# A change to a kernel

A Trainium2 kernel in raw Bass for eight cores. Each change is traced through the code before it is run; then its result is given, and at the end why.

## The inputs

From the reference program:

~~~python
D_MODEL = 1024
BATCH = 1
SEQ = 1024
DEPTH = 2
N_MIXERS = 4
HEAD_DIM = 64
N_HEADS = D_MODEL // HEAD_DIM
D_FF = 4 * D_MODEL
Q_BLOCK = 128
ROPE_THETA = 500000.0
ROT_DIM = HEAD_DIM // 4
RMS_EPS = 1e-6
NEG_INF = -1e30
FORCE_SCORE = 1e9
POOL_WINDOWS = (2, 4, 8, 16)
POOL_GROUP = D_MODEL // len(POOL_WINDOWS)
CONV_WIDTH = 3
NSA_KV_HEADS = 4
NSA_GROUP = N_HEADS // NSA_KV_HEADS
CMP_BLOCK = 32
CMP_STRIDE = 16
SLC_BLOCK = 64
SLC_TOPK = 16
WIN = 512
CMP_HIDDEN = 256
kernel_name = "hybrid_fox_pool_conv_nsa_trunk"
~~~

The reference program's inputs, by name, type and shape, before any split over the cores:

~~~text
x: float32 [1, 1024, 1024]
positions: int32 [1024]
l0_norm_mix: float32 [1024]
l0_fox_w_qkv: float32 [1024, 3072]
l0_fox_w_f: float32 [1024, 16]
l0_fox_b_f: float32 [16]
l0_fox_w_o: float32 [1024, 1024]
l0_norm_mlp: float32 [1024]
l0_mlp_w1: float32 [1024, 4096]
l0_mlp_w2: float32 [4096, 1024]
l1_norm_mix: float32 [1024]
l1_pool_w: float32 [4, 256, 256]
l1_pool_scale: float32 [1024]
l1_norm_mlp: float32 [1024]
l1_mlp_w1: float32 [1024, 4096]
l1_mlp_w2: float32 [4096, 1024]
l2_norm_mix: float32 [1024]
l2_conv_w_in: float32 [1024, 3072]
l2_conv_w: float32 [3, 1024]
l2_conv_w_out: float32 [1024, 1024]
l2_norm_mlp: float32 [1024]
l2_mlp_w1: float32 [1024, 4096]
l2_mlp_w2: float32 [4096, 1024]
l3_norm_mix: float32 [1024]
l3_nsa_w_in: float32 [1024, 2608]
l3_nsa_cmp_pe_k: float32 [32, 64]
l3_nsa_cmp_w1_k: float32 [2048, 256]
l3_nsa_cmp_w2_k: float32 [256, 64]
l3_nsa_cmp_pe_v: float32 [32, 64]
l3_nsa_cmp_w1_v: float32 [2048, 256]
l3_nsa_cmp_w2_v: float32 [256, 64]
l3_nsa_w_o: float32 [1024, 1024]
l3_norm_mlp: float32 [1024]
l3_mlp_w1: float32 [1024, 4096]
l3_mlp_w2: float32 [4096, 1024]
final_norm: float32 [1024]
~~~

## The kernel

This version passes the check below. Parts that the changes do not touch are left out, as marked.

~~~python
from contextlib import ExitStack
import numpy as np
import concourse.bass as bass
from concourse import mybir
F32 = mybir.dt.float32
F32R = mybir.dt.float32r
ACT = mybir.ActivationFunctionType
ALU = mybir.AluOpType
CORES = 8
T = 1024
D = 1024
P = 128
KD = D // P
HEADS = 16
HD = 64
PAIRS = HEADS // 2
FF = 4096
NF = FF // P
WINDOWS = (2, 4, 8, 16)
HALO = max(WINDOWS)
OWN = T // CORES
QN = OWN + HALO
Q2 = 2 * QN
FIRST_Q = T - QN
NT = T // P
HALF = 512
VQ = 256
VG = VQ + HEADS
V0_ORDER = (4, 5, 6, 7, 0, 1, 2, 3)
X_PIECES = [(0, HALF, HALF + 2 * P), (0, HALF + 2 * P, T), (0, 0, HALF)] + [(k, 0, T) for k in range(1, KD)]
FIRST_PIECES = len(X_PIECES) - KD + 1
SCALE = HD ** -0.5
EPS = 1e-6
NEG = -1e30
KB = 1024
ARENA = 206 * KB
RING_A, RING_B = 4, 16
SQ_BUFS = 3
SPLIT_AHEAD = 14
STAT_AT = 14
O_EARLY = 2
O_AHEAD = 5
O_LAST = 4
GROUP = HALF // P
GROUPS = NF // GROUP
FIRST_GROUPS = 3
KPAIRS = KD // 2
POOL_AT = 6
POOL_EARLY = 1
POOL_BEFORE_STAT = 2
WINDOWS_AHEAD = 5
FIRST_LIMIT = 8
FIRST_AHEAD = 2
UP1_AHEAD = 15
TAIL_AHEAD = 8
def unit_order():
    order = [("k", 0), ("q", 0)]
    for p in range(PAIRS - 1):
        order += [("q", p + 1), ("k", p + 1)]
        if p in (2, 4):
            order += [("v", p // 2, 0), ("v", p // 2, 1)]
    order += [("v", 3, 0), ("v", 3, 1)]
    order += [("o", j) for j in range(KD)]
# ... lines 64 to 76 left out
UNITS = unit_order()
U = {name: n for n, name in enumerate(UNITS)}
FIRST_B = U["o", 0]
UP1_ORDER = [name for name in UNITS if name[0] == "up1"]
def build(nc, weights, w_vg, x_t, x_own, b_f, gains, pool_scale, key_cols, mask, tri_in, ident_in, band_in, band_halo_in,
          gain_out, out):
    ctx = ExitStack()
    with ctx:
        def sem(name):
            return ctx.enter_context(nc.semaphore(name))
        base = (nc.sbuf_base + 31) // 32 * 32
        ctx.enter_context(nc.sbuf_tensor("arena", [P, ARENA // 4], F32))
        def at(name, shape, dt, off):
            return nc.alloc_sbuf_tensor_at(name, shape, dt, offset=base + off)
        ident = at("ident", [P, P], F32, 0)
# ... lines 92 to 102 left out
        pool_rstd = at("pool_rstd", [P, 2], F32, 6784)
        band_halo = at("window_band_halo", [HALO, len(WINDOWS) * HALO], F32, 6848)
        xr = at("residual", [P, KD * QN], F32, 7 * KB)
        sq_r = at("residual_squares", [P, KD * QN], F32, 7 * KB + 4608)
        GT = NT * HEADS
# ... lines 108 to 111 left out
        XG = 16 * KB
        xg = at("x_gain_parts", [P, 2 * KD * T], F32R, XG)
        VK = 80 * KB
# ... lines 115 to 120 left out
        RA = 112 * KB
        LP = 144 * KB
# ... lines 123 to 131 left out
        OT = 180 * KB
        o_t = at("attn_out_parts", [P, PAIRS * Q2], F32R, OT)
        HT = 189 * KB
        q_hi = [at(f"q_hi{i}", [P, Q2], F32R, HT + 1152 * i) for i in range(2)]
        q_lo = [at(f"q_lo{i}", [P, Q2], F32R, HT + 2304 + 1152 * i) for i in range(2)]
        SC = HT + 4608
# ... lines 138 to 141 left out
        row_inv = at("row_inv", [P, QN], F32, SC + 7488)
        o_f32 = at("attn_out_f32", [P, QN], F32, SC + 8064)
        q_half = at("q_half", [P, QN], F32, SC + 8640)
        q_f32 = at("q_f32", [P, QN], F32, SC + 9216)
        diag = at("rstd_diagonals", [P, 2 * P], F32, SC)
        h_t = at("h_parts", [P, KD * Q2], F32R, HT)
        g_t = at("pool_in_parts", [P, KD * Q2], F32R, OT)
        hid = at("hidden_parts", [P, NF * Q2], F32R, LP)
        z_hi, z_lo = (at(n, [P, D], F32R, HT + 4 * KB * i) for i, n in enumerate(("pool_z_hi", "pool_z_lo")))
        m_t = at("mlp1_in_parts", [P, KD * 2 * OWN], F32R, LP)
        band_hi, band_lo = (at(n, [P, len(WINDOWS) * OWN], F32R, LP + 8 * KB + 2 * KB * i) for i, n in enumerate(
            ("window_band_hi", "window_band_lo")))
        band_halo_hi, band_halo_lo = (at(n, [HALO, len(WINDOWS) * HALO], F32R, LP + 12 * KB + 256 * i) for i, n in enumerate(
            ("window_band_halo_hi", "window_band_halo_lo")))
        hid1 = [at(f"hidden_parts_1_{i}", [P, GROUP * 2 * OWN], F32R, LP + 18 * KB + 4 * KB * i) for i in range(3)]
        gain_row = at("gain_row", [P, D], F32, LP + 32 * KB)
        hid_nat = [at(f"hidden_nat{i}", [P, HALF], F32, OT + 2 * KB * i) for i in range(3)]
        x_nat = at("x_nat", [P, D], F32, HT)
        y_nat = at("y_nat", [P, D], F32, HT + 4 * KB)
        S2 = 198 * KB
        half_sb = [at(f"half_sb{i}", [P, 2 * QN], F32, S2 + 1152 * i) for i in range(2)]
        act_sb = [at(f"act_sb{i}", [P, 2 * QN], F32, S2 + 2304 + 1152 * i) for i in range(3)]
        both_sb = at("down_halves", [P, 2 * QN], F32, S2)
        z_halo = [[at(f"pool_z_halo{g}_{part}", [HALO, 2 * P], F32R, off) for part, off in enumerate(offs)] for g, offs in enumerate(
            ((S2 + 1152, S2 + 2176), (S2 + 3200, S2 + 4224), (S2 + 6400, HT + 8 * KB), (1536, 2560)))]
        y_sq = at("y_squares", [P, HALF], F32, S2)
        st_row = at("rstd_own_row", [P, QN], F32, S2 + 5760)
        st_ms = at("own_mean_square", [P, QN], F32, 1536)
        def ring_slot(n, off):
            return (at(f"w_raw{n}", [P, 1024], F32, off), at(f"w_lo{n}", [P, 1024], F32R, off),
                    at(f"w_hi{n}", [P, 1024], F32R, off + 4 * KB))
        ring_a = [ring_slot(f"a{i}", RA + 8 * KB * i) for i in range(RING_A)]
        a_places = [RA + 8 * KB * ((FIRST_B + i + RING_A - 1) % RING_A) for i in range(RING_A)]
        b_places = a_places[0:2] + [VK + 24 * KB, VK + 16 * KB] + a_places[2:4] + [XG + 8 * KB * i for i in range(8)]
        b_places += [VK, VK + 8 * KB]
        ring_b = [ring_slot(f"b{i}", off) for i, off in enumerate(b_places)]
        def slot_of(u):
            return ring_a[(u + RING_A - 1) % RING_A] if u < FIRST_B else ring_b[(u - FIRST_B) % RING_B]
        ps = ctx.enter_context(nc.psum_tensor("acc", [P, 8 * HALF], F32))
        def bank(b, n=HALF):
            return ps[:, b * HALF:b * HALF + n]
# ... lines 183 to 203 left out
        max_step, max_done, sub_done, exp_done = sem("max_step"), sem("max_done"), sem("sub_done"), sem("exp_done")
        p_hi_done, p_lo_done = sem("p_hi_done"), sem("p_lo_done")
        sum_step, sum_full, sum_packed, inv_done = sem("sum_step"), sem("sum_full"), sem("sum_packed"), sem("inv_done")
        pv_full, o_done, o_hi_done, o_lo_done = sem("pv_full"), sem("o_done"), sem("o_hi_done"), sem("o_lo_done")
        o_full, dn0_full, z_full = sem("o_full"), sem("dn0_full"), sem("z_full")
        x1_step, x2_step, x3_done = sem("x1_step"), sem("x2_step"), sem("x3_done")
        h_hi, h_lo, g_hi, g_lo, m_hi, m_lo = (sem(n) for n in ("h_hi", "h_lo", "g_hi", "g_lo", "m_hi", "m_lo"))
        sq1_step, sq2_done, sq2_added, sq3_done = (sem(n) for n in ("sq1_step", "sq2_done", "sq2_added", "sq3_done"))
        o_stat, dn0_stat, pool_stat = sem("o_stat"), sem("dn0_stat"), sem("pool_stat")
        inv1_step, inv3_step = sem("inv1_step"), sem("inv3_step")
        up_full, up_half, up_sum, up_relu, up_sq, hid_hi, hid_lo = (sem(n) for n in (
            "up_full", "up_half", "up_sum", "up_relu", "up_sq", "hid_hi", "hid_lo"))
        z_hi_done, z_lo_done, band_hi_done, band_lo_done, pooled = (sem(n) for n in (
            "z_hi_done", "z_lo_done", "band_hi_done", "band_lo_done", "pooled"))
        nat_full, nat_done = sem("nat_full"), sem("nat_done")
        relu1, sq1, turned, hid1_hi, hid1_lo = (sem(n) for n in ("relu1", "relu1_squared", "turned", "hid1_hi", "hid1_lo"))
        dn_full, y_sum, ss_done, fin_step, fin_rt = (sem(n) for n in ("dn_full", "y_sum", "ss_done", "fin_step", "fin_rt"))
        y_gain, y_done = sem("y_gain"), [sem(f"y_done{i}") for i in range(2)]
        y_out = [sem(f"y_out{i}") for i in range(2)]
        block = ctx.enter_context(nc.Block())
        proj = [("v", 0, t) for t in V0_ORDER] + [("k", 0, 0), ("q", 0), ("k", 0, 1)]
        for p in range(PAIRS - 1):
            proj += [("k", p + 1, 0), ("q", p + 1), ("k", p + 1, 1)]
            if p in (2, 4):
                proj += [("v", p // 2, t) for t in range(NT)]
        proj += [("v", 3, t) for t in range(NT)]
        PROJ = {name: n for n, name in enumerate(proj)}
        K1_BANK = 3
        LAST_V_BANKS = (4, 5, 0, 1, 2, 3, 4, 5)
# ... lines 233 to 240 left out
        def proj_bank(n):
            return proj_banks[n]
        PV_BANKS = [6] * (PAIRS - 1) + [4]
        O_BANKS, DN0_BANKS = tuple(range(KD)), (6, 7)
        O_STAT_BANK, DN0_STAT_BANKS, POOL_STAT_BANK = 7, (4, 5), 5
        def z_psum(g):
            return bank(g)[:, 0:2 * P], bank(g)[0:HALO, 2 * P:4 * P]
        def pooled_psum(j):
            return bank(4 + j % 4, P)
        BAND_HALVES = [slice(i * 2 * OWN, (i + 1) * 2 * OWN) for i in range(2)]
        SS = VG + 16
        def xr_cols(j, first=0):
            return slice(j * QN + first, (j + 1) * QN)
        def tokens3(a, n, j0, j1, c0, c1):
            return a[:, :].rearrange("p (k n) -> p k n", n=n)[:, j0:j1, c0:c1]
        def up_banks(i):
            v = ps[:, 2 * (i % 3) * HALF:(2 * (i % 3) + 2) * HALF].rearrange("p (b n) -> p b n", n=HALF)
            return v[:, :, 0:QN], v[:, :, QN:Q2]
# ... lines 259 to 268 left out
            if what == "dn0":
                parts = NF // KD - 1
                return (dn0_used, parts * name[1] + name[2] + 1) if name[2] < parts else (dn0_full, name[1] + 1)
            if what == "pool":
                return z_full, 2 * name[1] + 2
            if what == "up1":
                return up1_used, UP1_ORDER.index(name) + 1
            return dn1_used, name[1] + 1
        def split_limits():
            limits = {}
            for j in range(KD):
                limits["o", j] = U["o", 0] + min(O_AHEAD + j, KD + O_LAST)
                limits["dn0", j] = U["dn0", j, 0] + NF // KD + SPLIT_AHEAD - 3
            limits["dn0", KD - 1] = limits["dn0", KD - 2]
            for j in range(KD):
                limits["pool", j] = limits["dn0", KD - 1] + max(0, j - WINDOWS_AHEAD + 1)
            for i in range(NF // 2):
                limits["up0", i, 0] = U["up0", 2 * i] + min(5 + i, SPLIT_AHEAD)
                limits["up0", i, 1] = U["up0", 2 * i] + 1 + min(5 + i, SPLIT_AHEAD)
            limits["first"] = U["up1", FIRST_GROUPS - 1, KPAIRS - 1] + FIRST_LIMIT
            limits["up1", FIRST_GROUPS - 1] = limits["first"] + FIRST_AHEAD
            for c in range(FIRST_GROUPS, GROUPS):
                limits["up1", c] = U["up1", c, KPAIRS - 1] + 1 + UP1_AHEAD
            limits["up1", GROUPS - 1] = U["dn1", (GROUPS - FIRST_GROUPS - 1) * GROUP] + TAIL_AHEAD
            for c in range(GROUPS - FIRST_GROUPS, GROUPS):
# ... lines 294 to 296 left out
        LIMIT = split_limits()
        @block.sync
        def _(sp):
            def load_unit(u):
# ... lines 301 to 306 left out
                else:
# ... lines 308 to 314 left out
                    elif b < RING_B - 2:
                        sp.wait_ge(proj_full, len(proj))
                    elif b < RING_B:
                        sp.wait_ge(pv_full, PAIRS)
# ... lines 319 to 336 left out
            sp.dma_start(band[:, :], band_in).then_inc(band_s, 16)
            sp.dma_start(band_halo[:, :], band_halo_in).then_inc(band_halo_s, 16)
            for u in range(1, RING_A):
                load_unit(u)
            sp.wait_ge(ncol_done, 1)
            sp.dma_start(xr[:, :], x_own).then_inc(xr_s, 16)
            for u in range(4, len(UNITS)):
                load_unit(u)
                if u == U["up1", FIRST_GROUPS, 0]:
                    sp.wait_ge(dn0_full, KD)
                    sp.dma_start(gain_row[:, :], gain_out.to_broadcast([P, D])).then_inc(gout_s, 16)
            for i in range(2):
# ... lines 349 to 353 left out
        def _(gp):
            gp.memset(ones[:, :], 1.0).then_inc(consts_ready, 1)
            for i in range(2):
                gp.memset(q_hi[i][:, :].bitcast(F32), 0.0).then_inc(q_zeroed, 1)
                gp.memset(q_lo[i][:, :].bitcast(F32), 0.0).then_inc(q_zeroed, 1)
            gp.memset(gate_e[:, 0:HEADS], 0.0).then_inc(e_zeroed, 1)
            for p in range(PAIRS):
                gp.wait_ge(max_step, 3 * p + 3)
                gp.partition_all_reduce(max_all[:, :], max_tmp[p % 2][:, 0:Q2], P, bass.bass_isa.ReduceOp.max).then_inc(max_done, 1)
            n = KD * QN
            gp.wait_ge(x1_step, 2 * KD)
            gp.wait_ge(up_full, 4)
            gp.tensor_tensor(sq_r[:, :], xr[:, :], xr[:, :], ALU.mult).then_inc(sq1_step, 1)
            for step in range(3):
                n //= 2
                gp.wait_ge(sq1_step, step + 1)
                gp.tensor_tensor(sq_r[:, 0:n], sq_r[:, 0:n], sq_r[:, n:2 * n], ALU.add).then_inc(sq1_step, 1)
            for j in range(1, KD - 1):
                if j == 1:
                    gp.wait_ge(sq2_done, 1)
                else:
                    gp.wait_ge(sq2_added, j - 1)
                gp.wait_ge(sq2_done, j + 1)
                gp.tensor_tensor(sq_r[:, 0:QN], sq_r[:, 0:QN], sq_r[:, j * QN:(j + 1) * QN], ALU.add).then_inc(sq2_added, 1)
        def split_wait(eng, u):
            if u < FIRST_B:
                eng.wait_ge(w_in_a[(u + RING_A - 1) % RING_A], 16 * (u // RING_A + 1))
            else:
                b = u - FIRST_B
                eng.wait_ge(w_in_b[b % RING_B], 16 * (b // RING_B + 1))
        @block.scalar
        def _(act):
            split_at = [0]
            def split_until(n):
                for u in range(split_at[0], min(n, len(UNITS))):
                    raw, _, hi = slot_of(u)
                    split_wait(act, u)
                    act.activation(hi[:, :], raw[:, :], ACT.Copy).then_inc(w_hi, 1)
                    split_at[0] = u + 1
            def root(i, n, ms, rt):
                act.wait_ge(ms_done, i + 1)
                act.activation(rt[:, 0:n], ms[:, 0:n], ACT.Sqrt).then_inc(rt_done, 1)
            def v_part(q, t):
                n = PROJ["v", q, t]
                act.wait_ge(proj_full, n + 1)
                if q == 0:
                    act.wait_ge(gate_step, 1)
                elif t == 0:
                    act.wait_ge(pv_full, 2 * q)
                act.activation(v_hi[:, t * VQ:(t + 1) * VQ], bank(proj_bank(n), VQ), ACT.Copy,
                               scale=rstd_col[:, t:t + 1]).then_inc(v_hi_done, 1)
            def k_part(p, c):
                n = PROJ["k", p, c]
                act.wait_ge(proj_full, n + 1)
                act.activation(k_hi[:, c * HALF:(c + 1) * HALF], bank(proj_bank(n)), ACT.Copy).then_inc(k_hi_done, 1)
            def q_parts(p):
                n = PROJ["q", p]
                act.wait_ge(proj_full, n + 1)
                if p:
                    act.wait_ge(q_step, 2 * p - 1)
                act.activation(q_half[:, :], ps[:, proj_bank(n) * HALF + QN:proj_bank(n) * HALF + Q2], ACT.Copy).then_inc(q_half_done, 1)
                act.wait_ge(q_step, 2 * p + 2)
                if p == 0:
                    act.wait_ge(q_zeroed, 4)
                for half in range(2):
                    r = slice(half * HD, (half + 1) * HD)
                    act.activation(q_hi[p % 2][r, half * QN:(half + 1) * QN], q_f32[r, :], ACT.Copy).then_inc(q_hi_done, 1)
            act.wait_ge(consts_ready, 1)
            act.activation(fin[:, 6:7], ones[:, 0:1], ACT.Sqrt).then_inc(consts_ready, 1)
            act.wait_ge(gains_s, 16)
            for n, (k, c0, c1) in enumerate(X_PIECES):
                act.wait_ge(x_in[n], 16)
                act.activation(xg[:, k * T + c0:k * T + c1], x_stage[k][:, c0:c1], ACT.Copy, scale=gain_sb[:, k:k + 1]).then_inc(xg_hi, 1)
                if n == 0 or k:
                    c = slice(k * VG, (k + 1) * VG)
                    act.wait_ge(vg_in[k], 16)
                    act.activation(vg_hi[:, c], vg_raw[:, c], ACT.Copy).then_inc(vg_hi_done, 1)
                if n < FIRST_PIECES - 1:
                    continue
# ... lines 433 to 437 left out
            act.wait_ge(ident_s, 16)
            act.activation(mask_r[:, :], mask_f32[:, :], ACT.Copy).then_inc(consts_ready, 1)
            act.activation(ident_r[:, :], ident[:, :], ACT.Copy).then_inc(consts_ready, 1)
            root(0, NT, tok_stat[:, 0:NT], tok_stat[:, NT:2 * NT])
            for t in V0_ORDER:
# ... lines 443 to 446 left out
            act.wait_ge(gate_act, 1)
            act.activation(gate_l[:, :], gate_l[:, :], ACT.Exp, scale=-1.0).then_inc(gate_act, 1)
            act.wait_ge(gate_act, 2)
            act.activation(gate_l[:, :], gate_l[:, :], ACT.Ln, bias=1.0).then_inc(gate_act, 1)
            act.wait_ge(row_full, 1)
            act.activation(rstd_row[:, :], bank(6)[:, 2 * P - QN:2 * P], ACT.Copy).then_inc(row_done, 1)
            k_part(0, 0)
            q_parts(0)
            split_until(4)
            k_part(0, 1)
            for p in range(PAIRS):
# ... lines 458 to 462 left out
                for t in range(NT):
                    s = NT * p + t
                    act.wait_ge(s_full, s + 1)
                    for half in range(2):
                        c0 = (s % 4) * HALF + half * QN
                        act.activation(lg[:, t * Q2 + half * QN:t * Q2 + (half + 1) * QN], ps[:, c0:c0 + QN], ACT.Identity,
                                       bias=ncol[:, t * HEADS + 2 * p + half:t * HEADS + 2 * p + half + 1],
                                       scale=key_scale[:, t:t + 1]).then_inc(s_used, 1)
                def pack_sums(pair):
                    act.wait_ge(sum_full, pair + 1)
                    if pair:
                        act.wait_ge(inv_done, pair)
                    for half in range(2):
                        r = slice(half * HD, (half + 1) * HD)
                        act.activation(sum_own[r, :], bank(7)[r, half * QN:(half + 1) * QN], ACT.Copy).then_inc(sum_packed, 1)
                def attn_out(pair):
                    act.wait_ge(o_done, 2 * pair + 2)
                    act.activation(o_t[:, pair * Q2:pair * Q2 + QN], o_f32[:, :], ACT.Copy).then_inc(o_hi_done, 1)
                def probs(h):
                    act.wait_ge(sub_done, 2 * p + h + 1)
                    c = slice(h * NT * Q2 // 2, (h + 1) * NT * Q2 // 2)
                    act.activation(lg[:, c], lg[:, c], ACT.Exp).then_inc(exp_done, 1)
                def prob_part(h):
                    c = slice(h * NT * Q2 // 2, (h + 1) * NT * Q2 // 2)
                    act.wait_ge(exp_done, 2 * p + h + 1)
                    act.activation(p_hi[p % 2][:, c], lg[:, c], ACT.Copy).then_inc(p_hi_done, 1)
                if p < PAIRS - 1:
                    if p >= 2:
# ... lines 491 to 524 left out
            for j in range(KD):
                split_until(LIMIT["o", j])
                act.wait_ge(x1_step, 2 * j + 2)
                act.activation(h_t[:, j * Q2:j * Q2 + QN], xr[:, xr_cols(j)], ACT.Copy, scale=gain_sb[:, KD + j:KD + j + 1]).then_inc(h_hi, 1)
            def hid_part(i):
                act.wait_ge(up_sq, i + 1)
                act.activation(tokens3(hid, Q2, 2 * i, 2 * i + 2, 0, QN), act_sb[i % 3][:, :].rearrange("p (b n) -> p b n", n=QN),
                               ACT.Copy).then_inc(hid_hi, 1)
            act.activation(fin[:, 6:7], ones[:, 0:1], ACT.Sqrt).then_inc(consts_ready, 1)
            for i in range(NF // 2):
                a = act_sb[i % 3]
                act.wait_ge(up_full, i + 1)
                if i >= 2:
                    act.wait_ge(up_sum, i - 1)
                act.activation(half_sb[i % 2][:, :].rearrange("p (b n) -> p b n", n=QN), up_banks(i)[1], ACT.Copy).then_inc(up_half, 1)
                if i:
                    hid_part(i - 1)
                split_until(LIMIT["up0", i, 0])
                act.wait_ge(up_sum, i + 1)
                act.activation(a[:, :], a[:, :], ACT.Relu).then_inc(up_relu, 1)
                split_until(LIMIT["up0", i, 1])
                act.wait_ge(up_relu, i + 1)
                act.activation(a[:, :], a[:, :], ACT.Square).then_inc(up_sq, 1)
            hid_part(NF // 2 - 1)
            def z_part(g):
                act.wait_ge(z_full, g + 1)
                own, halo = z_psum(g)
                act.activation(z_hi[:, g * 2 * P:(g + 1) * 2 * P], own, ACT.Copy).then_inc(z_hi_done, 1)
                act.activation(z_halo[g][0][:, :], halo, ACT.Copy).then_inc(z_hi_done, 1)
            for j in range(KD):
                act.wait_ge(x2_step, 3 * j + 3)
                act.activation(sq_r[:, j * QN:(j + 1) * QN], xr[:, xr_cols(j)], ACT.Square).then_inc(sq2_done, 1)
                act.activation(g_t[:, j * Q2:j * Q2 + QN], xr[:, xr_cols(j)], ACT.Copy,
                               scale=gain_sb[:, 2 * KD + j:2 * KD + j + 1]).then_inc(g_hi, 1)
                if j == POOL_AT:
                    for g in range(POOL_EARLY):
                        z_part(g)
                split_until(LIMIT["dn0", j])
            for g in range(POOL_EARLY, POOL_BEFORE_STAT):
                z_part(g)
            root(1, 2, tok_stat, tok_stat[:, NT:2 * NT])
            act.wait_ge(rstd_done, 2)
            act.wait_ge(band_s, 16)
            act.wait_ge(band_halo_s, 16)
            for c in BAND_HALVES:
                act.activation(band_hi[:, c], band[:, c], ACT.Copy, scale=pool_rstd[:, 0:1]).then_inc(band_hi_done, 1)
                if c.start == 0:
                    act.activation(band_halo_hi[:, :], band_halo[:, :], ACT.Copy, scale=pool_rstd[0:HALO, 1:2]).then_inc(band_hi_done, 1)
            for g in range(POOL_BEFORE_STAT, len(WINDOWS)):
                z_part(g)
            for j in range(KD):
                act.wait_ge(x3_done, j + 1)
                act.activation(m_t[:, j * 2 * OWN:j * 2 * OWN + OWN], xr[:, xr_cols(j, HALO)], ACT.Copy,
                               scale=gain_sb[:, 3 * KD + j:3 * KD + j + 1]).then_inc(m_hi, 1)
                act.activation(sq_r[:, j * OWN:(j + 1) * OWN], xr[:, xr_cols(j, HALO)], ACT.Square).then_inc(sq3_done, 1)
                split_until(LIMIT["pool", j])
            split_until(LIMIT["first"])
            for b in range(2):
                act.wait_ge(nat_full, b + 1)
                act.activation(x_nat[:, b * HALF:(b + 1) * HALF], bank(4 + b), ACT.Copy).then_inc(nat_done, 1)
            def positive(c):
                act.wait_ge(up1_used, UP1_ORDER.index(("up1", c, KPAIRS - 1)) + 1)
                if c >= 3:
                    act.wait_ge(turned, c - 2)
                act.activation(hid_nat[c % 3][:, :], bank(c % 4), ACT.Relu).then_inc(relu1, 1)
                act.wait_ge(relu1, c + 1)
                act.activation(hid_nat[c % 3][:, :], hid_nat[c % 3][:, :], ACT.Square).then_inc(sq1, 1)
            def hid1_part(c):
                act.wait_ge(turned, c + 1)
                if c >= 3:
                    act.wait_ge(dn1_used, GROUP * (c - 2))
                act.activation(tokens3(hid1[c % 3], 2 * OWN, 0, GROUP, 0, OWN), bank(4 + c % 2).rearrange("p (i n) -> p i n", n=OWN),
                               ACT.Copy).then_inc(hid1_hi, 1)
            for c in range(FIRST_GROUPS):
                positive(c)
# ... lines 600 to 615 left out
            act.wait_ge(y_gain, 1)
            act.activation(y_nat[:, 0:HALF], y_nat[:, 0:HALF], ACT.Copy, scale=fin[:, 6:7]).then_inc(y_done[0], 1)
        @block.vector
        def _(dve):
            split_at = [0]
            def split_until(n):
                for u in range(split_at[0], min(n, len(UNITS))):
                    raw, lo, hi = slot_of(u)
                    dve.wait_ge(w_hi, u + 1)
                    dve.tensor_tensor(lo[:, :], raw[:, :], hi[:, :].bitcast(F32), ALU.subtract).then_inc(w_lo, 1)
                    split_at[0] = u + 1
            def rstd(i, full, src, n, ms, rt, r0, nw, dst):
                dve.wait_ge(*full)
                dve.tensor_scalar(ms[:, 0:n], src, 1.0 / D, EPS, ALU.mult, ALU.add).then_inc(ms_done, 1)
                dve.wait_ge(rt_done, i + 1)
                dve.reciprocal(r0[:, 0:n], rt[:, 0:n]).then_inc(newton, 1)
                dve.wait_ge(newton, 4 * i + 1)
                dve.tensor_tensor(nw[:, 0:n], ms[:, 0:n], r0[:, 0:n], ALU.mult).then_inc(newton, 1)
                dve.wait_ge(newton, 4 * i + 2)
                dve.tensor_tensor(nw[:, 0:n], nw[:, 0:n], r0[:, 0:n], ALU.mult).then_inc(newton, 1)
                dve.wait_ge(newton, 4 * i + 3)
                dve.tensor_scalar(nw[:, 0:n], nw[:, 0:n], -0.5, 1.5, ALU.mult, ALU.add).then_inc(newton, 1)
                dve.wait_ge(newton, 4 * i + 4)
                dve.tensor_tensor(dst, r0[:, 0:n], nw[:, 0:n], ALU.mult).then_inc(rstd_done, 1)
            def v_part(q, t):
                dve.wait_ge(v_hi_done, NT * q + (V0_ORDER.index(t) if q == 0 else t) + 1)
                c = slice(t * VQ, (t + 1) * VQ)
                dve.scalar_tensor_tensor(v_lo[:, c], bank(proj_bank(PROJ["v", q, t]), VQ), rstd_col[:, t:t + 1],
                                         v_hi[:, c].bitcast(F32), ALU.mult, ALU.subtract).then_inc(v_lo_done, 1)
            def k_part(p, c):
                dve.wait_ge(k_hi_done, 2 * p + c + 1)
                cols = slice(c * HALF, (c + 1) * HALF)
                dve.tensor_tensor(k_lo[:, cols], bank(proj_bank(PROJ["k", p, c])), k_hi[:, cols].bitcast(F32),
                                  ALU.subtract).then_inc(k_lo_done, 1)
            def q_parts(p):
                dve.wait_ge(q_half_done, p + 1)
                dve.tensor_tensor(q_f32[:, :], bank(proj_bank(PROJ["q", p]), QN), q_half[:, :], ALU.add).then_inc(q_step, 1)
                dve.wait_ge(q_step, 2 * p + 1)
                if p == 0:
                    dve.wait_ge(row_done, 1)
                dve.tensor_tensor(q_f32[:, :], q_f32[:, :], rstd_row[:, :], ALU.mult).then_inc(q_step, 1)
                for half in range(2):
                    r, c = slice(half * HD, (half + 1) * HD), slice(half * QN, (half + 1) * QN)
                    dve.wait_ge(q_hi_done, 2 * p + half + 1)
                    dve.tensor_tensor(q_lo[p % 2][r, c], q_f32[r, :], q_hi[p % 2][r, c].bitcast(F32), ALU.subtract).then_inc(q_lo_done, 1)
            def squares_sum(k):
                if k >= 2:
                    dve.wait_ge(sq_added, k - 1)
                dve.wait_ge(sq_done, k + 1)
                dve.tensor_tensor(sq_sum[:, :], (sq_x[0] if k == 1 else sq_sum)[:, :], sq_x[k % SQ_BUFS][:, :], ALU.add).then_inc(sq_added, 1)
            for n, (k, c0, c1) in enumerate(X_PIECES):
                dve.wait_ge(xg_hi, n + 1)
# ... lines 668 to 717 left out
            def inverse_sums(p):
                dve.wait_ge(sum_packed, 2 * p + 2)
                dve.reciprocal(row_inv[:, :], sum_own[:, :]).then_inc(inv_done, 1)
            def attn_out(p):
                dve.wait_ge(inv_done, p + 1)
                dve.wait_ge(pv_full, p + 1)
                if p:
                    dve.wait_ge(o_lo_done, p)
                for half in range(2):
                    r, c = slice(half * HD, (half + 1) * HD), slice(half * QN, (half + 1) * QN)
                    dve.tensor_tensor(o_f32[r, :], bank(PV_BANKS[p])[r, c], row_inv[r, :], ALU.mult).then_inc(o_done, 1)
            def attn_part(p):
                dve.wait_ge(o_hi_done, p + 1)
                dve.tensor_tensor(o_t[:, p * Q2 + QN:(p + 1) * Q2], o_f32[:, :], o_t[:, p * Q2:p * Q2 + QN].bitcast(F32),
                                  ALU.subtract).then_inc(o_lo_done, 1)
            for p in range(PAIRS):
# ... lines 734 to 742 left out
                def shifted(h):
                    dve.wait_ge(max_done, p + 1)
                    v = lg[:, :].rearrange("p (t n) -> p t n", n=Q2)[:, h * NT // 2:(h + 1) * NT // 2, :]
                    dve.tensor_tensor(v, v, max_all[:, :].unsqueeze(1).broadcast_to([P, NT // 2, Q2]),
                                      ALU.subtract).then_inc(sub_done, 1)
                def sums():
                    n = NT * Q2
                    dve.wait_ge(exp_done, 2 * p + 2)
                    if p:
                        dve.wait_ge(sum_full, p)
                    for step in range(3):
                        n //= 2
                        if step:
                            dve.wait_ge(sum_step, 3 * p + step)
                        a = lg if step == 0 else sum_tmp
                        dve.tensor_tensor(sum_tmp[:, 0:n], a[:, 0:n], a[:, n:2 * n], ALU.add).then_inc(sum_step, 1)
                def prob_part(h):
                    c = slice(h * NT * Q2 // 2, (h + 1) * NT * Q2 // 2)
                    dve.wait_ge(p_hi_done, 2 * p + h + 1)
                    dve.tensor_tensor(p_lo[p % 2][:, c], lg[:, c], p_hi[p % 2][:, c].bitcast(F32), ALU.subtract).then_inc(p_lo_done, 1)
                if p < PAIRS - 1:
                    if p >= 2:
# ... lines 765 to 805 left out
            for j in range(KD):
# ... lines 807 to 814 left out
                dve.scalar_tensor_tensor(h_t[:, j * Q2 + QN:(j + 1) * Q2], x, gain_sb[:, KD + j:KD + j + 1],
                                         h_t[:, j * Q2:j * Q2 + QN].bitcast(F32), ALU.mult, ALU.subtract).then_inc(h_lo, 1)
            def hid_part(i):
                dve.wait_ge(hid_hi, i + 1)
                dve.tensor_tensor(tokens3(hid, Q2, 2 * i, 2 * i + 2, QN, Q2), act_sb[i % 3][:, :].rearrange("p (b n) -> p b n", n=QN),
                                  tokens3(hid, Q2, 2 * i, 2 * i + 2, 0, QN).bitcast(F32), ALU.subtract).then_inc(hid_lo, 1)
            for i in range(NF // 2):
                dve.wait_ge(up_half, i + 1)
                if i >= 3:
                    dve.wait_ge(hid_lo, i - 2)
                dve.tensor_tensor(act_sb[i % 3][:, :].rearrange("p (b n) -> p b n", n=QN), up_banks(i)[0],
                                  half_sb[i % 2][:, :].rearrange("p (b n) -> p b n", n=QN), ALU.add).then_inc(up_sum, 1)
# ... lines 827 to 829 left out
                split_until(LIMIT["up0", i, 1])
                if i == STAT_AT // 2 + 2:
                    dve.wait_ge(o_stat, 1)
                    dve.tensor_scalar(st_ms[:, :], bank(O_STAT_BANK, QN), 1.0 / D, EPS, ALU.mult, ALU.add).then_inc(inv1_step, 1)
                    dve.wait_ge(inv1_step, 1)
                    dve.reciprocal(st_row[:, :], st_ms[:, :]).then_inc(inv1_step, 1)
            hid_part(NF // 2 - 1)
            def z_part(g):
                own, halo = z_psum(g)
                c = slice(g * 2 * P, (g + 1) * 2 * P)
                dve.wait_ge(z_hi_done, 2 * g + 2)
                dve.tensor_tensor(z_lo[:, c], own, z_hi[:, c].bitcast(F32), ALU.subtract).then_inc(z_lo_done, 1)
                dve.tensor_tensor(z_halo[g][1][:, :], halo, z_halo[g][0][:, :].bitcast(F32), ALU.subtract).then_inc(z_lo_done, 1)
            dve.wait_ge(inv1_step, 2)
            for j in range(KD):
                x = xr[:, xr_cols(j)]
                dve.wait_ge(dn0_full, j + 1)
                dve.tensor_tensor(both_sb[:, :].rearrange("p (b n) -> p b n", n=QN),
                                  bank(DN0_BANKS[j % 2], Q2).rearrange("p (b n) -> p b n", n=QN),
                                  st_row[:, :].unsqueeze(1).broadcast_to([P, 2, QN]), ALU.mult).then_inc(x2_step, 1)
                for half in range(2):
                    dve.wait_ge(x2_step, 3 * j + 1 + half)
                    dve.tensor_tensor(x, both_sb[:, half * QN:(half + 1) * QN], x, ALU.add).then_inc(x2_step, 1)
                dve.wait_ge(g_hi, j + 1)
                dve.scalar_tensor_tensor(g_t[:, j * Q2 + QN:(j + 1) * Q2], x, gain_sb[:, 2 * KD + j:2 * KD + j + 1],
                                         g_t[:, j * Q2:j * Q2 + QN].bitcast(F32), ALU.mult, ALU.subtract).then_inc(g_lo, 1)
                if j == POOL_AT:
                    for g in range(POOL_EARLY):
                        z_part(g)
                split_until(LIMIT["dn0", j])
            rstd(1, (dn0_stat, 2), ps[:, :].rearrange("p (b n) -> p b n", n=HALF)[:, DN0_STAT_BANKS[0]:DN0_STAT_BANKS[1] + 1, 0], 2, *(tok_stat[:, i * NT:(i + 1) * NT] for i in range(4)), pool_rstd[:, :])
            dve.wait_ge(rstd_done, 2)
            for i, c in enumerate(BAND_HALVES):
                dve.wait_ge(band_hi_done, 1 if i == 0 else 3)
                dve.scalar_tensor_tensor(band_lo[:, c], band[:, c], pool_rstd[:, 0:1], band_hi[:, c].bitcast(F32), ALU.mult,
                                         ALU.subtract).then_inc(band_lo_done, 1)
                if i == 0:
                    dve.wait_ge(band_hi_done, 2)
                    dve.scalar_tensor_tensor(band_halo_lo[:, :], band_halo[:, :], pool_rstd[0:HALO, 1:2],
                                             band_halo_hi[:, :].bitcast(F32), ALU.mult, ALU.subtract).then_inc(band_lo_done, 1)
            z_part(POOL_EARLY)
            def m_part(j):
                dve.wait_ge(m_hi, j + 1)
                dve.scalar_tensor_tensor(m_t[:, j * 2 * OWN + OWN:(j + 1) * 2 * OWN], xr[:, xr_cols(j, HALO)],
                                         gain_sb[:, 3 * KD + j:3 * KD + j + 1], m_t[:, j * 2 * OWN:j * 2 * OWN + OWN].bitcast(F32),
                                         ALU.mult, ALU.subtract).then_inc(m_lo, 1)
            dve.wait_ge(pscale_s, 16)
            for j in range(KD):
                x = xr[:, xr_cols(j, HALO)]
                dve.wait_ge(pooled, j + 1)
                dve.scalar_tensor_tensor(x, pooled_psum(j), pscale_sb[:, j:j + 1], x, ALU.mult, ALU.add).then_inc(x3_done, 1)
                if POOL_EARLY + j + 1 < len(WINDOWS):
                    z_part(POOL_EARLY + j + 1)
# ... lines 883 to 886 left out
            def hid1_part(c):
                dve.wait_ge(hid1_hi, c + 1)
                h = hid1[c % 3]
                dve.tensor_tensor(tokens3(h, 2 * OWN, 0, GROUP, OWN, 2 * OWN), bank(4 + c % 2).rearrange("p (i n) -> p i n", n=OWN),
                                  tokens3(h, 2 * OWN, 0, GROUP, 0, OWN).bitcast(F32), ALU.subtract).then_inc(hid1_lo, 1)
            split_until(LIMIT["first"])
            split_until(LIMIT["up1", FIRST_GROUPS - 1])
# ... lines 894 to 930 left out
        def _(pe):
            xg_hi_t = lambda k, c0, n: xg[:, k * T + c0:k * T + c0 + n]
            xg_lo_t = lambda k, c0, n: xg[:, (KD + k) * T + c0:(KD + k) * T + c0 + n]
            def bank_free(n):
                if proj_bank(n) < 4:
                    pairs = proj[n][1] if proj[n][0] == "k" else PAIRS
                    pe.wait_ge(s_used, 2 * (NT * pairs - 3 + proj_bank(n)))
                    return
                name = proj[max(m for m in range(n) if proj_bank(m) == proj_bank(n))]
                pe.wait_ge(*{"v": lambda: (v_lo_done, NT * name[1] + (V0_ORDER.index(name[2]) if name[1] == 0 else name[2]) + 1),
                             "k": lambda: (k_lo_done, 2 * name[1] + name[2] + 1),
                             "q": lambda: (q_step, 2 * name[1] + 1)}[name[0]]())
# ... lines 943 to 986 left out
            def sums(p):
                pe.wait_ge(sum_step, 3 * p + 3)
                if p:
                    pe.wait_ge(sum_packed, 2 * p)
                pe.matmul(bank(7, Q2), ones[:, :], sum_tmp[:, 0:Q2], start=True, stop=True).then_inc(sum_full, 1)
# ... lines 992 to 1025 left out
            def token_step(dst, w, lo, hi, src, k, first, last):
                wide = lambda: pe.matmul(dst[:, 0:Q2], hi[:, w], src[:, k * Q2:(k + 1) * Q2], start=first, stop=last)
                if first:
                    wide()
                mm = pe.matmul(dst[:, 0:QN], lo[:, w], src[:, k * Q2:k * Q2 + QN], start=False, stop=False)
                return mm if first else wide()
# ... lines 1032 to 1084 left out
            def attn_product(j, k):
                u = U["o", j]
                _, lo, hi = slot_of(u)
                if k == 0:
                    pe.wait_ge(w_lo, u + 1)
                if j == 0 or k == PAIRS - 1:
                    pe.wait_ge(o_lo_done, k + 1)
                mm = token_step(bank(O_BANKS[j]), slice(k * P, (k + 1) * P), lo, hi, o_t, k, k == 0, k == PAIRS - 1)
                if k == PAIRS - 1:
                    mm.then_inc(o_full, 1)
# ... lines 1095 to 1124 left out
            def pool_product(g):
# ... lines 1126 to 1128 left out
                pe.wait_ge(g_lo, 2 * g + 2)
                pe.wait_ge(up_sum, NF // 2)
                for out_z, first, last in zip(z_psum(g), (HALO, 0), (QN, HALO)):
                    for kt in range(2):
                        x = (2 * g + kt) * Q2
                        c = slice(((g % 2) * 2 + kt) * 2 * P, ((g % 2) * 2 + kt + 1) * 2 * P)
                        x_hi, x_lo = g_t[:, x + first:x + last], g_t[:, x + QN + first:x + QN + last]
                        pe.matmul(out_z, x_hi, hi[:, c], start=(kt == 0), stop=False)
                        pe.matmul(out_z, x_lo, hi[:, c], start=False, stop=False)
                        mm = pe.matmul(out_z, x_hi, lo[:, c], start=False, stop=(kt == 1))
                mm.then_inc(z_full, 1)
            def pool_windows(j):
                g = j // 2
                out_p = pooled_psum(j)
                halo_p = out_p[:, 0:HALO]
                own, halo = slice(g * OWN, (g + 1) * OWN), slice(g * HALO, (g + 1) * HALO)
                z, zh = slice(j * P, (j + 1) * P), slice(j % 2 * P, (j % 2 + 1) * P)
                pe.wait_ge(z_lo_done, 2 * g + 2)
                pe.wait_ge(band_lo_done, 2 if g < 2 else 3)
                if j >= 4:
                    pe.wait_ge(x3_done, j - 3)
                pe.matmul(out_p, z_hi[:, z], band_hi[:, own], start=True, stop=False)
                pe.matmul(halo_p, z_halo[g][0][:, zh], band_halo_hi[:, halo], start=False, stop=False)
                pe.matmul(halo_p, z_halo[g][0][:, zh], band_halo_lo[:, halo], start=False, stop=False)
                pe.matmul(halo_p, z_halo[g][1][:, zh], band_halo_hi[:, halo], start=False, stop=False)
                pe.matmul(out_p, z_hi[:, z], band_lo[:, own], start=False, stop=False)
                pe.matmul(out_p, z_lo[:, z], band_hi[:, own], start=False, stop=True).then_inc(pooled, 1)
            pe.wait_ge(inv1_step, 1)
            for j in range(KD):
                if j >= 2:
                    pe.wait_ge(x2_step, 3 * (j - 2) + 1)
                for part in range(NF // KD):
                    u = U["dn0", j, part]
                    _, lo, hi = slot_of(u)
                    pe.wait_ge(w_lo, u + 1)
                    for kk in range(KD):
                        k = part * KD + kk
                        if j == 0 and k % 2 == 0:
                            pe.wait_ge(hid_lo, k // 2 + 1)
                        mm = token_step(bank(DN0_BANKS[j % 2]), slice(kk * P, (kk + 1) * P), lo, hi, hid, k, k == 0, k == NF - 1)
                    mm.then_inc(*((dn0_used, 1) if part < NF // KD - 1 else (dn0_full, 1)))
                if j == POOL_AT:
                    for g in range(POOL_EARLY):
                        pool_product(g)
            def stat(first, last, start):
                for i, c in enumerate((HALO, 0)):
                    mm = pe.matmul(bank(DN0_STAT_BANKS[i], 1), sq_r[:, first + c:first + c + P], ones[:, 0:1], start=start, stop=last)
                mm.then_inc(dn0_stat, 1)
# ... lines 1177 to 1198 left out
            def turn(c):
                pe.wait_ge(sq1, c + 1)
                if c >= 2:
                    pe.wait_ge(hid1_lo, c - 1)
                else:
                    pe.wait_ge(nat_done, c + 1)
                if c == 1:
                    pe.wait_ge(inv3_step, 1)
                for i in range(GROUP):
                    mm = pe.transpose(bank(4 + c % 2)[:, i * P:(i + 1) * P], hid_nat[c % 3][:, i * P:(i + 1) * P], ident[:, :])
                mm.then_inc(turned, 1)
# ... lines 1210 to 1229 left out
            for j in range(KD + WINDOWS_AHEAD):
                if j < KD:
                    pool_windows(j)
                if j >= WINDOWS_AHEAD:
                    k = j - WINDOWS_AHEAD
                    pe.wait_ge(m_lo, k + 1)
                    for c in range(FIRST_GROUPS):
                        if k == 0:
                            pe.wait_ge(z_lo_done, 2 * c + 2)
                        up_group(c, k)
            pe.wait_ge(rstd_done, 2)
# ... lines 1241 to 1277 left out
    def tiles(w, c0, n):
        return w.reshape(-1, P, w.shape[1])[:, :, c0:c0 + n].transpose(1, 0, 2).reshape(P, -1)
# ... lines 1280 to 1285 left out
        "dn0": lambda j, part: tiles(w2_0[part * D:(part + 1) * D], j * P, P),
# ... lines 1287 to 1291 left out
def kernel(**inputs):
# ... lines 1293 to 1307 left out
    for core in range(CORES):
# ... lines 1309 to 1320 left out
    args = [nc.dram_tensor(f"in_{n}", cores[0][n].shape, F32, kind="ExternalInput").ap() for n in names]
    args.append(nc.dram_tensor("out", (OWN, D), F32, kind="ExternalOutput").ap())
# ... lines 1323 to 1326 left out
~~~

## The check

Each version is built for the chip and then run in the instruction-level simulator with its race detector on. The run must end, and the outputs must be finite and agree with the reference within bounds. A version can fail by a data race, a semaphore race, a deadlock, NaN or inf, wrong values, a read of memory that it has not written, or a refusal by the build. The simulator fills memory that was never written with NaN and refuses most reads of bytes that still belong to an earlier tile.

## Change 1, to the kernel above

~~~diff
--- before.py
+++ after.py
@@ -42,13 +42,15 @@
 O_AHEAD = 5
 O_LAST = 4
 GROUP = HALF // P
+STACK = (slice(0, HALO), slice(32, 32 + HALO), slice(64, 64 + HALO))
+STACKED = STACK[2].stop
 GROUPS = NF // GROUP
 FIRST_GROUPS = 3
 KPAIRS = KD // 2
 POOL_AT = 6
 POOL_EARLY = 1
 POOL_BEFORE_STAT = 2
-WINDOWS_AHEAD = 5
+WINDOWS_AHEAD = 4
 FIRST_LIMIT = 8
 FIRST_AHEAD = 2
 UP1_AHEAD = 15
@@ -151,8 +153,7 @@
         m_t = at("mlp1_in_parts", [P, KD * 2 * OWN], F32R, LP)
         band_hi, band_lo = (at(n, [P, len(WINDOWS) * OWN], F32R, LP + 8 * KB + 2 * KB * i) for i, n in enumerate(
             ("window_band_hi", "window_band_lo")))
-        band_halo_hi, band_halo_lo = (at(n, [HALO, len(WINDOWS) * HALO], F32R, LP + 12 * KB + 256 * i) for i, n in enumerate(
-            ("window_band_halo_hi", "window_band_halo_lo")))
+        band_stack = at("window_band_halo_parts", [STACKED, len(WINDOWS) * HALO], F32R, LP + 12 * KB)
         hid1 = [at(f"hidden_parts_1_{i}", [P, GROUP * 2 * OWN], F32R, LP + 18 * KB + 4 * KB * i) for i in range(3)]
         gain_row = at("gain_row", [P, D], F32, LP + 32 * KB)
         hid_nat = [at(f"hidden_nat{i}", [P, HALF], F32, OT + 2 * KB * i) for i in range(3)]
@@ -162,8 +163,8 @@
         half_sb = [at(f"half_sb{i}", [P, 2 * QN], F32, S2 + 1152 * i) for i in range(2)]
         act_sb = [at(f"act_sb{i}", [P, 2 * QN], F32, S2 + 2304 + 1152 * i) for i in range(3)]
         both_sb = at("down_halves", [P, 2 * QN], F32, S2)
-        z_halo = [[at(f"pool_z_halo{g}_{part}", [HALO, 2 * P], F32R, off) for part, off in enumerate(offs)] for g, offs in enumerate(
-            ((S2 + 1152, S2 + 2176), (S2 + 3200, S2 + 4224), (S2 + 6400, HT + 8 * KB), (1536, 2560)))]
+        z_stack = [at(f"pool_z_halo_parts{g}", [STACKED, 2 * P], F32R, off) for g, off in enumerate(
+            (S2 + 1152, S2 + 3200, S2 + 6400, 1536))]
         y_sq = at("y_squares", [P, HALF], F32, S2)
         st_row = at("rstd_own_row", [P, QN], F32, S2 + 5760)
         st_ms = at("own_mean_square", [P, QN], F32, 1536)
@@ -213,8 +214,9 @@
         inv1_step, inv3_step = sem("inv1_step"), sem("inv3_step")
         up_full, up_half, up_sum, up_relu, up_sq, hid_hi, hid_lo = (sem(n) for n in (
             "up_full", "up_half", "up_sum", "up_relu", "up_sq", "hid_hi", "hid_lo"))
-        z_hi_done, z_lo_done, band_hi_done, band_lo_done, pooled = (sem(n) for n in (
-            "z_hi_done", "z_lo_done", "band_hi_done", "band_lo_done", "pooled"))
+        stacks_zeroed = sem("stacks_zeroed")
+        z_hi_done, z_lo_done, z_twice_done, band_hi_done, band_lo_done, pooled = (sem(n) for n in (
+            "z_hi_done", "z_lo_done", "z_twice_done", "band_hi_done", "band_lo_done", "pooled"))
         nat_full, nat_done = sem("nat_full"), sem("nat_done")
         relu1, sq1, turned, hid1_hi, hid1_lo = (sem(n) for n in ("relu1", "relu1_squared", "turned", "hid1_hi", "hid1_lo"))
         dn_full, y_sum, ss_done, fin_step, fin_rt = (sem(n) for n in ("dn_full", "y_sum", "ss_done", "fin_step", "fin_rt"))
@@ -278,7 +280,7 @@
             limits = {}
             for j in range(KD):
                 limits["o", j] = U["o", 0] + min(O_AHEAD + j, KD + O_LAST)
-                limits["dn0", j] = U["dn0", j, 0] + NF // KD + SPLIT_AHEAD - 3
+                limits["dn0", j] = U["dn0", j, 0] + NF // KD + SPLIT_AHEAD - 3 + (j >= POOL_AT)
             limits["dn0", KD - 1] = limits["dn0", KD - 2]
             for j in range(KD):
                 limits["pool", j] = limits["dn0", KD - 1] + max(0, j - WINDOWS_AHEAD + 1)
@@ -368,6 +370,10 @@
                 n //= 2
                 gp.wait_ge(sq1_step, step + 1)
                 gp.tensor_tensor(sq_r[:, 0:n], sq_r[:, 0:n], sq_r[:, n:2 * n], ALU.add).then_inc(sq1_step, 1)
+            gp.wait_ge(hid_lo, NF // 2)
+            gp.wait_ge(inv1_step, 2)
+            for g in range(len(WINDOWS)):
+                gp.memset(z_stack[g][:, :].bitcast(F32), 0.0).then_inc(stacks_zeroed, 1)
             for j in range(1, KD - 1):
                 if j == 1:
                     gp.wait_ge(sq2_done, 1)
@@ -375,6 +381,8 @@
                     gp.wait_ge(sq2_added, j - 1)
                 gp.wait_ge(sq2_done, j + 1)
                 gp.tensor_tensor(sq_r[:, 0:QN], sq_r[:, 0:QN], sq_r[:, j * QN:(j + 1) * QN], ALU.add).then_inc(sq2_added, 1)
+            gp.wait_ge(dn0_full, KD)
+            gp.memset(band_stack[:, :].bitcast(F32), 0.0).then_inc(stacks_zeroed, 1)
         def split_wait(eng, u):
             if u < FIRST_B:
                 eng.wait_ge(w_in_a[(u + RING_A - 1) % RING_A], 16 * (u // RING_A + 1))
@@ -548,9 +556,12 @@
             hid_part(NF // 2 - 1)
             def z_part(g):
                 act.wait_ge(z_full, g + 1)
+                act.wait_ge(stacks_zeroed, len(WINDOWS))
                 own, halo = z_psum(g)
+                act.activation(z_stack[g][STACK[0], :], halo, ACT.Copy).then_inc(z_hi_done, 1)
                 act.activation(z_hi[:, g * 2 * P:(g + 1) * 2 * P], own, ACT.Copy).then_inc(z_hi_done, 1)
-                act.activation(z_halo[g][0][:, :], halo, ACT.Copy).then_inc(z_hi_done, 1)
+                act.wait_ge(z_hi_done, 2 * g + 1)
+                act.activation(z_stack[g][STACK[2], :], z_stack[g][STACK[0], :].bitcast(F32), ACT.Copy).then_inc(z_twice_done, 1)
             for j in range(KD):
                 act.wait_ge(x2_step, 3 * j + 3)
                 act.activation(sq_r[:, j * QN:(j + 1) * QN], xr[:, xr_cols(j)], ACT.Square).then_inc(sq2_done, 1)
@@ -569,7 +580,9 @@
             for c in BAND_HALVES:
                 act.activation(band_hi[:, c], band[:, c], ACT.Copy, scale=pool_rstd[:, 0:1]).then_inc(band_hi_done, 1)
                 if c.start == 0:
-                    act.activation(band_halo_hi[:, :], band_halo[:, :], ACT.Copy, scale=pool_rstd[0:HALO, 1:2]).then_inc(band_hi_done, 1)
+                    act.wait_ge(stacks_zeroed, len(WINDOWS) + 1)
+                    for r in STACK[0:2]:
+                        act.activation(band_stack[r, :], band_halo[:, :], ACT.Copy, scale=pool_rstd[0:HALO, 1:2]).then_inc(band_hi_done, 1)
             for g in range(POOL_BEFORE_STAT, len(WINDOWS)):
                 z_part(g)
             for j in range(KD):
@@ -839,7 +852,7 @@
                 c = slice(g * 2 * P, (g + 1) * 2 * P)
                 dve.wait_ge(z_hi_done, 2 * g + 2)
                 dve.tensor_tensor(z_lo[:, c], own, z_hi[:, c].bitcast(F32), ALU.subtract).then_inc(z_lo_done, 1)
-                dve.tensor_tensor(z_halo[g][1][:, :], halo, z_halo[g][0][:, :].bitcast(F32), ALU.subtract).then_inc(z_lo_done, 1)
+                dve.tensor_tensor(z_stack[g][STACK[1], :], halo, z_stack[g][STACK[0], :].bitcast(F32), ALU.subtract).then_inc(z_lo_done, 1)
             dve.wait_ge(inv1_step, 2)
             for j in range(KD):
                 x = xr[:, xr_cols(j)]
@@ -858,16 +871,16 @@
                         z_part(g)
                 split_until(LIMIT["dn0", j])
             rstd(1, (dn0_stat, 2), ps[:, :].rearrange("p (b n) -> p b n", n=HALF)[:, DN0_STAT_BANKS[0]:DN0_STAT_BANKS[1] + 1, 0], 2, *(tok_stat[:, i * NT:(i + 1) * NT] for i in range(4)), pool_rstd[:, :])
+            z_part(POOL_EARLY)
             dve.wait_ge(rstd_done, 2)
             for i, c in enumerate(BAND_HALVES):
-                dve.wait_ge(band_hi_done, 1 if i == 0 else 3)
+                dve.wait_ge(band_hi_done, 1 if i == 0 else 4)
                 dve.scalar_tensor_tensor(band_lo[:, c], band[:, c], pool_rstd[:, 0:1], band_hi[:, c].bitcast(F32), ALU.mult,
                                          ALU.subtract).then_inc(band_lo_done, 1)
                 if i == 0:
                     dve.wait_ge(band_hi_done, 2)
-                    dve.scalar_tensor_tensor(band_halo_lo[:, :], band_halo[:, :], pool_rstd[0:HALO, 1:2],
-                                             band_halo_hi[:, :].bitcast(F32), ALU.mult, ALU.subtract).then_inc(band_lo_done, 1)
-            z_part(POOL_EARLY)
+                    dve.scalar_tensor_tensor(band_stack[STACK[2], :], band_halo[:, :], pool_rstd[0:HALO, 1:2],
+                                             band_stack[STACK[0], :].bitcast(F32), ALU.mult, ALU.subtract).then_inc(band_lo_done, 1)
             def m_part(j):
                 dve.wait_ge(m_hi, j + 1)
                 dve.scalar_tensor_tensor(m_t[:, j * 2 * OWN + OWN:(j + 1) * 2 * OWN], xr[:, xr_cols(j, HALO)],
@@ -1144,13 +1157,13 @@
                 own, halo = slice(g * OWN, (g + 1) * OWN), slice(g * HALO, (g + 1) * HALO)
                 z, zh = slice(j * P, (j + 1) * P), slice(j % 2 * P, (j % 2 + 1) * P)
                 pe.wait_ge(z_lo_done, 2 * g + 2)
+                pe.wait_ge(z_twice_done, g + 1)
+                pe.wait_ge(band_hi_done, 3)
                 pe.wait_ge(band_lo_done, 2 if g < 2 else 3)
                 if j >= 4:
                     pe.wait_ge(x3_done, j - 3)
                 pe.matmul(out_p, z_hi[:, z], band_hi[:, own], start=True, stop=False)
-                pe.matmul(halo_p, z_halo[g][0][:, zh], band_halo_hi[:, halo], start=False, stop=False)
-                pe.matmul(halo_p, z_halo[g][0][:, zh], band_halo_lo[:, halo], start=False, stop=False)
-                pe.matmul(halo_p, z_halo[g][1][:, zh], band_halo_hi[:, halo], start=False, stop=False)
+                pe.matmul(halo_p, z_stack[g][:, zh], band_stack[:, halo], start=False, stop=False)
                 pe.matmul(out_p, z_hi[:, z], band_lo[:, own], start=False, stop=False)
                 pe.matmul(out_p, z_lo[:, z], band_hi[:, own], start=False, stop=True).then_inc(pooled, 1)
             pe.wait_ge(inv1_step, 1)
~~~

### Trace

1. Hunks in order.
   - `STACK` (rows 0-15, 32-47, 64-79), `STACKED` = 80, and `WINDOWS_AHEAD` 5→4.
   - `band_halo_hi/lo` become `band_stack` [80, 64] F32R at LP+12 KB.
   - `z_halo` pairs become `z_stack[g]` [80, 256] F32R at S2+1152, S2+3200, S2+6400 and 1536.
   - New semaphores `stacks_zeroed` and `z_twice_done`.
   - The `dn0` split limit gains 1 from j=6.
   - GpSimd: four memsets before the sq2 adds, one after.
   - ACT `z_part`: new wait, halo first, extra copy. ACT band: two stack copies.
   - DVE: `z_part` output, wait 3→4, STACK[2] band part, `z_part(1)` moved up.
   - PE: two new waits, three halo matmuls become one.

2. Arithmetic of the single matmul. Rows 0-15 pair z_hi with band hi. Rows 32-47 pair z_lo (`z_stack[g][STACK[1], :]`) with band hi, since `for r in STACK[0:2]` writes hi twice. Rows 64-79 pair z_hi with band lo. These are the three removed products. Gap rows 16-31 and 48-63 are zero in both operands, written by the memsets over `[:, :]`. The sum is unchanged.

3. Bytes of the stacks. Each `z_stack` row is 1024 B: S2+1152..2176, S2+3200..4224, S2+6400..7424, 1536..2560. S2 + 8 KB is the arena end, so 7424 fits. `st_row` is S2+5760..6336 and `both_sb` is S2..S2+1152, and neither overlaps. Overlaps: `half_sb[1]` (S2+1152..2304), `act_sb[0]` and `act_sb[1]` (S2+2304..4608), `st_ms` (1536..2112), and late `y_sq` (S2..S2+2048).

4. Can a memset hit live `act_sb` or `half_sb`? GpSimd has `gp.wait_ge(hid_lo, NF // 2)`, value 16. The last DVE `hid_part(15)` waits for `hid_hi` 16, which waits for `up_sq` 16, then `up_relu` 16, then `up_sum` 16. The last reads of `half_sb` and `act_sb` precede that count. `st_ms` is last read by the reciprocal that makes `inv1_step` 2, also waited for. Closed for the named tenants.

5. Rows 16-79 at 1536..2560 are new, and names near there are partly left out. `st_ms` already takes 1536..2112 on all 128 rows. For 2112..2560 the old `z_halo[3][0]` overwrote rows 0-15, so no full-height tensor needed after z group 3 can sit there. One that dies between the memset and that old write would be hit, such as `tok_stat`, whose address is left out. That stays an unseen risk. At S2+6400 the old group-2 tile bounds it the same way. `y_sq` is written in the final stage, after the window products whose chain contains both the memset and the PE read.

6. `band_stack` lies inside `hid` (LP, 36 KB). Its memset follows `gp.wait_ge(dn0_full, KD)`, so every down product reading `hid` has ended. `m_t` ends at LP+8 KB, `band_lo` at LP+12 KB, and `hid1` starts at LP+18 KB. Nothing touches the 256 B.

7. GpSimd deadlock? `inv1_step` 2 comes from `o_stat`, and the `sq1_step` work GpSimd does for these squares is already issued. The memsets precede the sq2 adds, and those waits need only ACT squares. ACT at j=6 enters `z_part(0)` and waits for `stacks_zeroed` 4, which needs neither j=6 nor z. For 5, GpSimd needs `sq2_done` up to 7 and `dn0_full` 8. ACT has issued all eight squares before the band code. No cycle.

8. `z_part` counts. For g=0 the halo copy makes `z_hi_done` 1 and the own copy 2. ACT waits for 1, then copies to rows 64-79 and raises `z_twice_done`. For g=3 the counts are 7 and 8, with wait 7. The same-engine read is guarded. DVE waits for 2g+2, so ACT has finished both PSUM reads of bank g before DVE reads it. The ACT second copy touches SBUF only: a read of rows 0-15 (shared read with DVE) and a write of rows 64-79 against the DVE write of rows 32-47. Disjoint rows.

9. Band counts. ACT makes 1 (`band_hi` half 0), 2 (STACK[0]), 3 (STACK[1]), 4 (half 1). Per the Trainium skill's PSUM page, ScalarE's queue is strict FIFO. DVE waits for 1 before half 0, for 2 before reading STACK[0], and for 4 before half 1. `band_lo_done` is 1, 2 (STACK[2]), 3. PE waits for `band_hi_done` 3, covering rows 32-47, and for `band_lo_done` 2 or 3, covering rows 64-79 and the half. For g=2, count 3 implies the half-1 hi part. ACT writes only after `stacks_zeroed` 5, and DVE follows through `band_hi_done`. All five writers reach PE by a chain.

10. Does PE see z zeros and all rows? `z_lo_done` 2g+2 and `z_twice_done` g+1 are waited for, and ACT passed `stacks_zeroed` 4 first. No never-written row remains among the 80.

11. Operands. Inputs start at partition 0 and outputs at 32 or 64, 16 rows each. The DVE instructions keep both SBUF inputs in quadrant 0, so the Vector page's two-quadrant hazard is absent. The same page models output quadrant changes as merely held. The matmul is [80,128] by [80,16] into 16 columns, one bank. The F32R memset goes through `.bitcast(F32)`, as for `q_hi`. PSUM bits: `out_p` opened with start=True set columns 0-15, so the halo product adds.

12. DVE order. `z_part(1)` now follows `rstd(1, ...)`. It needs `z_hi_done` 4, which ACT issues before `root(1)`, so DVE finds it done. `z_lo_done` order remains 0, 1, 2, 3. The following `rstd_done` wait still guards `pool_rstd`.

13. PE with four windows ahead runs 12 trips. At j=4, `pool_windows(4)` waits for `x3_done` 1 and `z_lo_done` 6, then `up_group(c, 0)` waits for `m_lo` 1. At j=7, `x3_done` 4 and `m_lo` 4 come from products already issued (pooled 7 by then, even if the left-out DVE lines lag one part). At j=11, k=7 needs only pooled 8. Banks 0-2 are freed by `z_lo_done` 2, 4, 6.

14. Split limits. At j=6, U(dn0,6,0)+4+14-3+1 = U+16, so the last unit is U+15, whose ring predecessor U-1 precedes dn0 part (6,0) and is used. In the pool loop j=4 adds U+16 (predecessor U, used) and j=7 reaches U+19 (predecessor U+3, also dn0 of j=6). All predecessors are consumed before ACT or DVE arrives. The limit grows with the shorter lead, so the weights PE needs at k=0 come no later. `load_unit`, the exact unit order and part of `split_limits` are left out, but no cycle shows.

15. Weighing. No printed line gives a fault. The riskiest new access is the early full-height memset of `z_stack`, closed for visible tenants by `gp.wait_ge(hid_lo, NF // 2)` and `gp.wait_ge(inv1_step, 2)`. What remains open is an unseen tenant of 2112..2560 or a builder rule on shifted partitions. The forecast is that the version should pass.

Verdict before the run: it passes the check (chance of passing: 84 in 100).

### Result

The version passed the check. It also gave the right result on a Trainium2 chip.

## Why change 1 passed

A near version failed with a data race:

~~~text
PsumBankConflict: PSUM bank conflict (core 0): DVE READ(acc) and the earlier Activation READ(acc) both use PSUM bank 0, partitions 0-31, and nothing orders them: the earlier instruction is Activation instruction #477 and engine DVE is only synchronized with Activation instructions through #476.
Prior Instruction I-1535 : ACT Activation out=[dt.float32r@pool_z_halo_parts0_139_set+16384:[[256, 16], [1, 256]]] in=[dt.float32@acc_set+256:[[4096, 16], [1, 256]], 0, 1, 0] func=ActivationFunctionType.Copy  update:S[z_twice_done]++1
[cut]
~~~

From that version to this one:

~~~diff
--- before.py
+++ after.py
@@ -559,7 +559,8 @@
                 act.wait_ge(stacks_zeroed, len(WINDOWS))
                 own, halo = z_psum(g)
+                act.activation(z_stack[g][STACK[0], :], halo, ACT.Copy).then_inc(z_hi_done, 1)
                 act.activation(z_hi[:, g * 2 * P:(g + 1) * 2 * P], own, ACT.Copy).then_inc(z_hi_done, 1)
-                act.activation(z_stack[g][STACK[0], :], halo, ACT.Copy).then_inc(z_hi_done, 1)
-                act.activation(z_stack[g][STACK[2], :], halo, ACT.Copy).then_inc(z_twice_done, 1)
+                act.wait_ge(z_hi_done, 2 * g + 1)
+                act.activation(z_stack[g][STACK[2], :], z_stack[g][STACK[0], :].bitcast(F32), ACT.Copy).then_inc(z_twice_done, 1)
             for j in range(KD):
                 act.wait_ge(x2_step, 3 * j + 3)
~~~

The place most easily broken is the third copy in ACT's `z_part`, which fills rows `STACK[2]`. DVE's `z_part` waits only for `dve.wait_ge(z_hi_done, 2 * g + 2)` and then reads `own` and `halo` in PSUM bank g. In the near version the third copy took `halo` from PSUM and raised only `z_twice_done`, which DVE never waits for. The message names that pair for bank 0: the ACT read that updates `z_twice_done`, instruction #477, against a DVE read, with DVE synchronized only through #476. In this version the copy reads `z_stack[g][STACK[0], :].bitcast(F32)` in SBUF. Both PSUM reads by ACT now raise `z_hi_done`, so count 2g+2 covers them. The Trainium skill's PSUM page gives the rule: two engines on one bank and quadrant collide, even when both only read.

The new source was written by ACT itself, so `act.wait_ge(z_hi_done, 2 * g + 1)` guards it. The halo copy was moved first, so that count means the halo copy is done. PE's `pe.wait_ge(z_twice_done, g + 1)` then covers rows 64-79. The gap rows are zero in both stacks, so the 80-row product equals the three it replaces. That the near version fails on a chip is likely by that page, but not run.

The trace in hindsight. The forecast was right. Step 8 decided it: "ACT has finished both PSUM reads of bank g before DVE reads it" and the second copy "touches SBUF only", which is exactly what the near version lacked. Steps 2, 9 and 10 close the product, the band counts and the zero rows; recounted, 1 to 4 on `band_hi_done` and 1 to 3 on `band_lo_done` hold. No conclusion of the trace is false, but two details are. Step 9 speaks of "All five writers", while `band_stack` has four: the GpSimd memset, the two ACT copies and the DVE subtraction. Step 3's list of overlaps leaves out `row_inv`, `o_f32` and `q_half`, which by the printed offsets share bytes with `z_stack[1]`; they belong to the attention stage, which is over before `hid_lo` reaches 16. The pass settles for this program the doubt of step 5 about an unseen tenant of 2112..2560, and the doubt of step 15 about outputs on shifted partitions. Steps 5, 13 and 14 leaned partly on left-out lines: the tenants below S2, DVE's `m_part` calls, `load_unit` and the unit order.

To carry over. When a copy out of a PSUM bank is added on one engine, check that the count another engine waits for before touching that bank and quadrant includes this copy, even if both only read; if the copy is instead fed from SBUF that the same engine just wrote, check for a wait on that write.
